# A change to a kernel

A Trainium2 kernel in raw Bass. Each change is traced through the code before it is run; then its result is given, and at the end why.

## The inputs

From the reference program:

~~~python
D_MODEL = 1024
BATCH = 1
SEQ = 512
DEPTH = 2
CHUNK = 64
N_META = 16
META_PAD = CHUNK - N_META
N_A_LAYERS = DEPTH // 2
N_B_LAYERS = DEPTH - N_A_LAYERS
ROPE_THETA = 10000.0
NORM_EPS = 1e-6
NEG_INF = -1e30
RET_HEADS = 4
RET_QK_DIM = D_MODEL // RET_HEADS
RET_V_DIM = 2 * RET_QK_DIM
RET_QK_WIDTH = RET_HEADS * RET_QK_DIM
RET_VAL_WIDTH = RET_HEADS * RET_V_DIM
RET_IN_WIDTH = 2 * RET_QK_WIDTH + 2 * RET_VAL_WIDTH
SWA_HEAD_DIM = 64
SWA_Q_HEADS = D_MODEL // SWA_HEAD_DIM
SWA_KV_HEADS = 4
SWA_GROUP = SWA_Q_HEADS // SWA_KV_HEADS
SWA_WINDOW = 128
WINDOW_CHUNKS = SWA_WINDOW // CHUNK
KV_WIDTH = SWA_KV_HEADS * SWA_HEAD_DIM
N_GROUPS = 4
EXPERTS_PER_GROUP = 4
N_EXPERTS = N_GROUPS * EXPERTS_PER_GROUP
EXPERT_FF = 256
TOP_K_INNER = 2
kernel_name = "yoco_retention_swa_sink_hier_moe"
_drawn_inputs = setup_inputs
def setup_inputs(seed: int = 0) -> dict:
    key = jax.random.key(seed)
    ks = jax.random.split(key, 24)
    f32 = jnp.float32
    def nrm(k, shape, fan_in):
        return jax.random.normal(k, shape, f32) * (fan_in ** -0.5)
    def gain(k, shape):
        return 1.0 + 0.02 * jax.random.normal(k, shape, f32)
    return {
        "x": jax.random.normal(ks[0], (BATCH, SEQ, D_MODEL), f32),
        "meta_tokens": jax.random.normal(ks[1], (N_META, D_MODEL), f32),
        "ret_norm": gain(ks[2], (N_A_LAYERS, D_MODEL)),
        "ret_w_in": nrm(ks[3], (N_A_LAYERS, D_MODEL, RET_IN_WIDTH), D_MODEL),
        "ret_w_out": nrm(ks[4], (N_A_LAYERS, RET_VAL_WIDTH, D_MODEL), RET_VAL_WIDTH),
        "kv_norm": gain(ks[5], (D_MODEL,)),
        "kv_w": nrm(ks[6], (D_MODEL, 2 * KV_WIDTH), D_MODEL),
        "kv_b": 0.02 * jax.random.normal(ks[7], (2 * KV_WIDTH,), f32),
        "swa_norm": gain(ks[8], (N_B_LAYERS, D_MODEL)),
        "swa_w_q": nrm(ks[9], (N_B_LAYERS, D_MODEL, SWA_Q_HEADS * SWA_HEAD_DIM), D_MODEL),
        "swa_b_q": 0.02 * jax.random.normal(ks[10], (N_B_LAYERS, SWA_Q_HEADS * SWA_HEAD_DIM), f32),
        "swa_sinks": 0.5 * jax.random.normal(ks[11], (N_B_LAYERS, SWA_Q_HEADS), f32),
        "swa_w_o": nrm(ks[12], (N_B_LAYERS, SWA_Q_HEADS * SWA_HEAD_DIM, D_MODEL), SWA_Q_HEADS * SWA_HEAD_DIM),
        "swa_b_o": 0.02 * jax.random.normal(ks[13], (N_B_LAYERS, D_MODEL), f32),
        "moe_norm": gain(ks[14], (DEPTH, D_MODEL)),
        "moe_w_group": nrm(ks[15], (DEPTH, D_MODEL, N_GROUPS), D_MODEL),
        "moe_w_router": nrm(ks[16], (DEPTH, D_MODEL, N_EXPERTS), D_MODEL),
        "moe_w_gate": nrm(ks[17], (DEPTH, N_EXPERTS, D_MODEL, EXPERT_FF), D_MODEL),
        "moe_w_up": nrm(ks[18], (DEPTH, N_EXPERTS, D_MODEL, EXPERT_FF), D_MODEL),
        "moe_w_down": nrm(ks[19], (DEPTH, N_EXPERTS, EXPERT_FF, D_MODEL), EXPERT_FF),
        "final_norm": gain(ks[20], (D_MODEL,)),
    }
def setup_inputs(seed=0):
    import zlib
    import numpy as np
    out = dict(_drawn_inputs(seed))
    spreads = {}
    factors = {'kv_norm': 6.954,
     'swa_norm': 7.414,
     'swa_b_q': 5.684,
     'swa_sinks': 8.0,
     'final_norm': 8.7,
     'kv_b': 3.83,
     'swa_b_o': 8.0}
    for name, (base, spread) in spreads.items():
        noise = np.random.default_rng([zlib.crc32(name.encode()), seed]).standard_normal(out[name].shape)
        drawn = base * np.exp(spread * noise) if base else spread * noise
        out[name] = __import__('jax').numpy.asarray(drawn.astype(out[name].dtype))
    for name, factor in factors.items():
        out[name] = (out[name] * factor).astype(out[name].dtype)
    return out
~~~

## The kernel

This version passes the check below. Parts that the changes do not touch are left out, as marked.

~~~python
import numpy as np
from contextlib import ExitStack
import concourse.bass as bass
from concourse import mybir
D = 1024
KT = D // 128
SEQ, N_META, CHUNK = 512, 16, 64
POS = N_META + SEQ
NT = SEQ // 128
META = NT
HALF = POS // 2
HEADS, QK, VD = 4, 256, 512
SHORT = 2 * N_META
KV_HEADS, HD = 4, 64
GROUPS, PER_GROUP = 4, 4
EXPERTS = GROUPS * PER_GROUP
FF = 256
EPS = 1e-6
BLK = 32
# ... lines 20 to 28 stand in the diff
        out.append([("single", singles + i) for i in range(4 - 2 * n)] + [("pair", pairs + i) for i in range(n)])
        pairs, singles = pairs + n, singles + 4 - 2 * n
    return out
PASSES = passes()
# ... lines 33 to 38 left out
def last_use(slot):
    return max(pass_of("single", j) for j in range(slot, EXPERTS, W_SLOTS))
def width(kind):
    return PAIR if kind == "pair" else BLK
def row_groups(k):
    groups, at = [], 0
    for kind in ("single", "pair"):
        units = [j for name, j in PASSES[k] if name == kind]
        if units:
            w, first = width(kind), units[0] * width(kind) + (SINGLES if kind == "single" else 0)
            groups.append((slice(at, at + w * len(units)), slice(first, first + w * len(units))))
            at += w * len(units)
# ... lines 51 to 60 stand in the diff
C_ID, C_ONE, C_512, C_TRI = 0, 128, 256, 384
C_REV, C_THR, C_VALID, C_NH, C_EPS, C_NUM, C_NUMB = (
# ... lines 63 to 69 stand in the diff
def tables():
# ... lines 71 to 81 left out
    c[:, C_VALID:C_VALID + 5] = 1.0
# ... lines 83 to 88 stand in the diff
    r[:, 0:POS], r[:, POS:2 * POS] = np.cos(ang), np.sin(ang)
# ... lines 90 to 99 left out
    for t in range(5):
        pos = np.arange(128, dtype=f) + (0 if t == META else N_META + 128 * t)
# ... lines 102 to 116 left out
        self.full, self.free = full, free
        self.total = [0] * 8
        self.at = {}
    def phase(self, order, rounds=1):
        per = [sum(1 for _, b in order if b == k) for k in range(8)]
        seen = list(self.total)
        for name, b in order:
            assert name not in self.at, name
            self.at[name] = (b, seen[b], per[b])
            seen[b] += 1
        self.total = [self.total[k] + rounds * per[k] for k in range(8)]
        return list(self.total)
# ... lines 129 to 134 left out
    def wait_full(self, eng, name, i=0):
        b, n, per = self.at[name]
        eng.wait_ge(self.full[b], i * per + (n + 1))
    def wait_read(self, eng, name, i=0):
        b, n, per = self.at[name]
        eng.wait_ge(self.free[b], i * per + (n + 1))
class Steps:
    def __init__(self, eng, sem):
        self.eng, self.sem, self.n, self.i, self.per, self.off = eng, sem, 0, None, 0, 0
# ... lines 144 to 150 left out
    def done(self, ins):
        ins.then_inc(self.sem, 1)
        if self.i is None:
            self.n += 1
        else:
            self.off += 1
    def wait(self):
        self.eng.wait_ge(self.sem, self.count())
# ... lines 159 to 161 left out
def build(nc, a, out):
    F, I, R = mybir.dt.float32, mybir.dt.int32, mybir.dt.float32r
    ALU, ACT, AX = mybir.AluOpType, mybir.ActivationFunctionType, mybir.AxisListType
    X = AX.X
    ctx = ExitStack()
    with ctx:
        def sem(name):
            return ctx.enter_context(nc.semaphore(name))
        def sb(name, shape, dt=F):
            return ctx.enter_context(nc.sbuf_tensor(name, shape, dt))
        def col0(t):
            return 0 if t == META else N_META + 128 * t
        def rows(t):
            return N_META if t == META else 128
        con = sb("con", [128, NCONST])
        ident, ones, mean512, tri = (con[:, c:c + 128] for c in (C_ID, C_ONE, C_512, C_TRI))
        gains = sb("gains", [128, 5, KT])
        G_RET, G_KV, G_SWA, G_MOE = 0, 1, 2, (3, 4)
        wr = sb("wr", [128, 2, KT, 20])
        h = sb("h", [128, 5, D])
        ss, var, rstd = sb("ss", [128, 5]), sb("var", [128, 5]), sb("rstd", [128, 5])
# ... lines 183 to 188 stand in the diff
                  ("xT", [128, KT, POS]),
                  ("arena", [128, ARENA]),
                  ("short", [128, 2 * KT * (SHORT + N_META)]))
        with ExitStack() as first:
            ring, xT, arena, short = (first.enter_context(nc.sbuf_tensor(n, shape, F)) for n, shape in shared)
# ... lines 194 to 201 left out
        down_rows = sb("down_rows", [128, 2, D])
# ... lines 203 to 217 left out
        cv = Carve()
        ret_xn = cv(5, D)
        cv.at = 0
# ... lines 221 to 249 left out
        cv = Carve()
# ... lines 251 to 257 stand in the diff
        cv.at = 22048
# ... lines 259 to 261 left out
        lg = small[:, SMALL - 100:SMALL].rearrange("p (t e) -> p t e", t=5)
# ... lines 263 to 273 stand in the diff
        xn = cv(5, D)
        gu_rows = arena[:, 23932:23932 + KT * 512]
        cv = Carve()
# ... lines 277 to 290 left out
        cv = Carve()
        fo = cv(NT, D)
# ... lines 293 to 298 stand in the diff
        kv_in, o_in, q_in = sem("w_kv_in"), sem("w_o_in"), [sem(f"w_q_in{c}") for c in range(2)]
        x_in = [sem(f"x_in_{t}") for t in range(5)]
        piece_in = [[sem(f"w_piece_in{n}_{m}") for m in range(4)] for n in range(2)]
        hi_made, lo_made, x_hi_made, x_lo_made, y_hi_made, y_split = (sem(n) for n in (
            "w_hi_made", "w_lo_made", "x_hi_made", "x_lo_made", "y_hi_made", "y_split"))
        short_made = sem("short_tile_made")
        o_summed, sq_summed = sem("outputs_summed"), sem("squares_summed")
# ... lines 306 to 308 left out
        MOE_TILES = [[0, 1, META, 2, 3], [0, 1, 2, 3]]
        A, B, C, E = 0, 2, 4, 6
        def norm_plan(tag, tiles, pairs=4):
# ... lines 312 to 323 left out
        t_blocks, t_blocks_end = {}, {}
# ... lines 325 to 331 stand in the diff
            for b in (2, 3):
# ... lines 333 to 361 left out
        def pair(b):
# ... lines 363 to 365 left out
        def sigs(names, tag):
            return {n: sem(f"{n}{tag}") for n in names.split()}
# ... lines 368 to 376 stand in the diff
            "swa_tables_in", "k_rotated", "V_ready", "VX_zeroed", "VX_ready"))
        kv_x_ready = sem("kv_features_ready")
        q_rot, m_ready, p_exp, snk_exp, p_scaled, first_parts_used, k_padded, bo_added = (sem(n) for n in (
            "q_rotated", "max_ready", "p_exp", "sink_exp", "p_scaled", "first_parts_used", "k_padded", "bo_added"))
        wo_b_in = sem("w_o_b_in")
        fin_done, s_out, fin_in = sem("final_done"), sem("out_stored"), sem("final_gain_in")
# ... lines 383 to 389 stand in the diff
        def by_row(w):
# ... lines 391 to 424 left out
        def flat(ap):
            return ap.rearrange("p a b -> p (a b)")
        def view(at, *shape):
            v = small[:, at:at + int(np.prod(shape))]
            if len(shape) == 1:
                return v
            names = "abc"[:len(shape)]
            return v.rearrange(f"p ({' '.join(names)}) -> p {' '.join(names)}", **dict(zip(names[1:], shape[1:])))
        sizes = dict(MASK=96, T1=5, TOP=5, EQ=20, OHG=20, EG=20, SEL=20, M1=5, M2=5, OH1=20, OH2=20, DX=5,
                     MA=80, MB=80, W1=5, W2=5, PRE=96, N_=16, D_=16, Z16=16, ID=16, PP=17, S_=16, OWN=16, SPAN=32, LEFT=16,
                     IL=16, CL2=32, CL=16, THR=18, WT=18, CA=16, CC=16, G64=16, HB=16, POSN=80, PC=80, DBL=80, SLOT=10,
                     LOOK=10, PLACE=10, PL=10, WE=10, GF=10, EO=16, XO=16, FREE=16, DIF=16, ET=64, CMP=512)
# ... lines 437 to 448 stand in the diff
            return t_blocks[l][b] + (k // 2 if b in (2, 3) else k) + 1
        def round_full(eng, l, b, k):
            eng.wait_ge(full[b], round_count(l, b, k))
# ... lines 452 to 458 stand in the diff
            at = 0
# ... lines 460 to 497 left out
        def _(sp):
# ... lines 499 to 531 left out
            def first_weights(l, ready):
# ... lines 533 to 552 stand in the diff
                    gate_up_weights(l, j, e, cond=wanted)
# ... lines 554 to 560 stand in the diff
                for k in range(ROUNDS):
# ... lines 562 to 564 left out
                    round_full(sp, l, gu_bank(k), k)
# ... lines 566 to 585 stand in the diff
# ... lines 586 to 588 left out
                        sp.dma_start(dst, src).then_inc(s_swat, 16)
            experts(0, attention_loads)
            sp.wait_ge(mo[0]["gathered3"], 32)
            sp.dma_start(ring[:, W_Q[1]], a["w_q"][1]).then_inc(q_in[1], 16)
# ... lines 593 to 599 stand in the diff
                sp.wait_ge(mo[1][f"y_out{j}"], results_stored(ROUNDS - 2 - j))
            sp.dma_start(fin_g, a["final_norm"].partition_broadcast(128)).then_inc(fin_in, 16)
            for t in range(NT):
                sp.wait_ge(fin_done, t + 1)
                sp.dma_start(out[0, 128 * t:128 * t + 128, :], fo[:, t, :]).then_inc(s_out, 16)
            sp.wait_ge(s_out, 16 * NT)
        @block.tensor
        def _(pe):
            mm = nc.tensor.matmul
# ... lines 609 to 769 left out
            def experts(l):
                m, tiles = mo[l], MOE_TILES[l]
# ... lines 772 to 787 left out
                fl.wait_free(pe, f"LG{l}")
# ... lines 789 to 794 stand in the diff
                mm(ps[:, 2, 0:n + 16], tri, masks(l)[:, 0:n + 16], start=True, stop=False)
# ... lines 796 to 799 left out
# ... lines 800 to 817 stand in the diff
                                                   xg[:, k % 2, 128 * c:128 * c + 128], ident)
                    last.then_inc(full[B_ROWS], 1)
# ... lines 820 to 836 left out
                def down_project(k):
                    weights_arrived(pe, down_in, down_again, l, k)
                    round_read(pe, l, B_HID, k)
                    for n, b in enumerate((B_YA, B_YB)):
# ... lines 841 to 846 left out
                        last.then_inc(full[b], 1)
                def late_weights(n):
# ... lines 849 to 852 left out
                    nc.tensor.transpose(ps[:, 4, 0:r], late_hot[n % 2][0:r], ident[0:r, 0:r]).then_inc(full[4], 1)
# ... lines 854 to 859 stand in the diff
# ... lines 860 to 996 left out
        def _(act):
            def squares(tiles, sig, junk, ready, only=None):
                for n, t in enumerate(tiles):
                    if only is not None and t != only:
                        continue
                    ready(t)
                    r = rows(t)
                    if n:
                        act.wait_ge(sig["sq_done"], n)
                    nc.scalar.activation(junk[0:r], h[0:r, t, :], ACT.Square,
                                         accum_out=ss[0:r, t:t + 1]).then_inc(sig["sq_done"], 1)
# ... lines 1008 to 1090 left out
            for n in (2, 3):
                out_chunk_used(act, n - 2)
# ... lines 1093 to 1108 stand in the diff
                    if k >= 2:
# ... lines 1110 to 1112 left out
                def load_rows(k):
                    if k < ROUNDS:
                        if k >= 2:
                            round_full(act, l, B_ROWS, k - 2)
                        for place, src in row_groups(k):
                            act.dma_start(xg[place, k % 2, :], slot_rows[src, :]).then_inc(m[f"x_in{k % 2}"], 16)
# ... lines 1119 to 1133 left out
                def late_weights(t):
                    name = f"OT{l}_{t}"
# ... lines 1136 to 1152 stand in the diff
                results_of(ROUNDS - 1)
            def after_retention(t):
                for hf in range(2):
                    fl.wait_read(act, f"W{hf}_4" if t == META else f"W{hf}_{'01' if t < 2 else '23'}")
            experts(0, after_retention)
            def query_features(n, t):
# ... lines 1159 to 1163 left out
                for k in range(KT):
                    last = nc.scalar.activation(xT[:, k, c], ps[:, b + k // 4, 128 * (k % 4):128 * (k % 4) + 128], ACT.Copy,
                                                scale=gains[:, G_SWA, k:k + 1])
# ... lines 1167 to 1213 left out
        def _(dve):
# ... lines 1215 to 1364 left out
            def experts(l):
                m, tiles, nt = mo[l], MOE_TILES[l], 5 - l
# ... lines 1367 to 1373 left out
                fl.wait_full(dve, f"LG{l}")
                if l == 0:
                    step.wait()
                    V_.tensor_copy(lg[0:N_META, META, :], ps[0:N_META, 6, 20 * META:20 * META + 20])
                V_.tensor_copy(flat(lg[:, 0:NT, :]), ps[:, 6, 0:20 * NT]).then_inc(free[6], 1)
                fl.wait_read(dve, f"LG{l}")
# ... lines 1380 to 1385 stand in the diff
                def over4(x):
                    return x.unsqueeze(2).to_broadcast([128, nt, 4])
                def first_max(src, top, eq, one):
                    step(V_.tensor_reduce(top, src, X, ALU.max))
                    step(V_.tensor_tensor(eq, src, over4(top), ALU.is_ge))
                    step(V_.tensor_tensor(eq, eq, rev, ALU.mult))
# ... lines 1392 to 1405 stand in the diff
                    step.done(V_.tensor_tensor(v(at, nt, 4, 4), v(OHG, nt, 4).unsqueeze(3).to_broadcast([128, nt, 4, 4]),
                                               v(oh, nt, 4).unsqueeze(2).to_broadcast([128, nt, 4, 4]), ALU.mult))
# ... lines 1408 to 1417 stand in the diff
                step(V_.tensor_tensor(v(W2, nt), v(W1, nt), v(DX, nt), ALU.mult))
                fl.wait_full(dve, f"RK{l}")
                count = ps[:, 2, 16 * nt:16 * nt + 16]
                def c16(x, n):
                    return x.unsqueeze(2).to_broadcast([128, 16, n])
                def each16(x):
                    return x.unsqueeze(1).to_broadcast([128, 16, 16])
                num = con[:, C_NUM:C_NUM + 16]
                passed = v(CMP, 16, THRESH)
                step(V_.tensor_tensor(passed, c16(count, THRESH),
# ... lines 1428 to 1442 stand in the diff
                step.done(V_.tensor_copy(span[:, 0, :], P0))
# ... lines 1444 to 1467 left out
                step(V_.scalar_tensor_tensor(v(CC, 16), v(CC, 16), float(BLK), v(HB, 16), ALU.mult, ALU.add))
# ... lines 1469 to 1477 stand in the diff
                step(V_.tensor_tensor(v(PC, nt, 16), v(PC, nt, 16), v(DBL, nt, 16), ALU.add))
                for at in (MA, MB):
                    step.done(V_.tensor_tensor(v(at, nt, 16), v(at, nt, 16), v(PC, nt, 16), ALU.mult))
                step.wait()
# ... lines 1482 to 1486 left out
                step.wait()
# ... lines 1488 to 1490 left out
                step(V_.tensor_tensor(look, look, wt.unsqueeze(1).to_broadcast([128, 10, 18]), ALU.mult))
# ... lines 1492 to 1524 stand in the diff
                step.done(V_.scalar_tensor_tensor(chosen(WE), chosen(PLACE), float(LATE), chosen(W1), ALU.is_lt, ALU.mult))
                step(V_.scalar_tensor_tensor(chosen(GF), chosen(PLACE), float(LATE), chosen(PLACE), ALU.is_lt, ALU.mult))
                V_.tensor_copy(slot_g[:, :, 0:nt], chosen(GF)).then_inc(m["gather_ready"], 1)
# ... lines 1528 to 1537 left out
                def widen(k):
                    round_full(dve, l, B_ROWS, k)
                    for g in range(2):
                        last = gained(xgT[:, k % 2], 0, g, G_MOE[l], 0, 128)
                    last.then_inc(free[B_ROWS], 1)
# ... lines 1543 to 1548 left out
                def results_of(k):
                    j = k % 2
                    round_full(dve, l, B_YB, k)
# ... lines 1552 to 1558 stand in the diff
# ... lines 1559 to 1738 left out
        def _(pool):
# ... lines 1740 to 1767 left out
# ... lines 1768 to 1782 stand in the diff
# ... lines 1783 to 1842 left out
        heads.append(np.stack([_pieces(x) for x in (qk, *vg)]))
# ... lines 1844 to 1870 left out
~~~

## The check

Each version is built for the chip and then run in the instruction-level simulator with its race detector on. The run must end, and the outputs must be finite and agree with the reference within bounds. A version can fail by a data race, a semaphore race, a deadlock, NaN or inf, wrong values, a read of memory that it has not written, or a refusal by the build. The simulator fills memory that was never written with NaN and refuses most reads of bytes that still belong to an earlier tile.

## Change 1, to the kernel above

~~~diff
--- before.py
+++ after.py
@@ -20,9 +20,10 @@
 PAIR = 2 * BLK
 RING = 3
 W_SLOTS = 6
-ROWS_SLOT = 3
-GUESSED = [4, 5, 0, 1, 2]
-PAIRS_IN_PASS = (2, 1, 2, 1, 1, 2, 2, 1, 0, 2, 2, 0)
+ROWS_SLOT = 5
+GUESSED = [0, 1, 2, 3, 4]
+GATHERED = 3
+PAIRS_IN_PASS = (2, 2, 0, 2, 1, 2, 2, 1, 0, 2, 2, 0)
 def passes():
     out, pairs, singles = [], 0, 0
     for n in PAIRS_IN_PASS:
@@ -51,10 +52,14 @@
     return groups
 def groups_until(k, first):
     return 16 * sum(len(row_groups(p)) for p in range(first, k + 1) if p % 2 == k % 2)
+def first_slot(k):
+    (_, slots), = row_groups(k)
+    return slots.start
 def most_blocks(tokens):
     return max((2 * tokens + (BLK - 1) * m) // BLK for m in range(2, EXPERTS + 1))
 assert most_blocks(POS) <= 3 * EXPERTS and ROUNDS % 2 == 0
-assert PASSES[0] == [("pair", 0), ("pair", 1)] and PASSES[-1] == [("single", EXPERTS - 4 + n) for n in range(4)]
+assert PASSES[:2] == [[("pair", 2 * k + n) for n in range(2)] for k in range(2)]
+assert PASSES[2] == [("single", n) for n in range(4)] and PASSES[-1] == [("single", EXPERTS - 4 + n) for n in range(4)]
 assert all(pass_of("pair", j) < pass_of("single", j) for j in range(EXPERTS))
 assert all(pass_of("single", j - W_SLOTS) < pass_of("pair", j) for j in range(W_SLOTS, EXPERTS))
 THRESH = (POS - 1) // BLK + 1
@@ -63,7 +68,8 @@
     512, 516, 533, 538, 543, 544, 560)
 C_IOTA = 576
 C_DECAY = C_IOTA + 128
-NCONST = C_DECAY + HEADS * N_META
+C_TOKEN = C_DECAY + HEADS * N_META
+NCONST = C_TOKEN + 5
 ENC_D, ENC_H = 16384, 4096
 NRT = 2 * POS + HEADS * POS
 NST = 5 * 32 * 3 + 512
@@ -83,6 +89,7 @@
     c[N_META:, C_VALID + META] = 0.0
     c[:, C_NH:C_NH + 5] = -0.5
     c[:, C_EPS] = EPS
+    c[:, C_TOKEN:C_TOKEN + 5] = np.arange(128)[:, None] + 128 * np.arange(5)[None, :]
     r = np.zeros((128, NRT), f)
     inv = (f(10000.0) ** (-np.arange(128, dtype=f) / f(128))).astype(f)
     ang = np.arange(POS, dtype=f)[None, :] * inv[:, None]
@@ -183,6 +190,7 @@
         e_of = sb("e_of", [128, 2, 4, EXPERTS], I)
         slot_i = sb("slot_i", [128, 2, 5], I)
         slot_g = sb("slot_g", [128, 2, 5], I)
+        token_i = sb("token_i", [128, 2, GATHERED], I)
         ps = ctx.enter_context(nc.psum_tensor("ps", [128, 8, 512], F))
         ARENA = 29440
         shared = (("ring", [128, RING, KT * 512]),
@@ -251,7 +259,8 @@
         gu_arena = cv(2, KT * 512)
         down_arena = cv(5, 2, D)
         yo = cv(2, D)
-        logit_f = arena[:, cv.at:cv.at + POS]
+        LOGITS = cv.at
+        logit_f = arena[:, LOGITS:LOGITS + POS]
         th, hid1, hid = cv(2, FF), cv(FF), cv(2, FF)
         hidT = cv(2, 128)
         next_junk = arena[:, cv.at - 1536:cv.at - 1536 + D]
@@ -263,11 +272,13 @@
         moe_junk = [first_junk, yo[:, 0, :]]
         x_words = xT[:, :, :].rearrange("p k c -> p (k c)")
         xg = x_words[:, 0:2 * D].rearrange("p (n c) -> p n c", n=2)
-        one_hot = xg[:, 1, 0:640].rearrange("p (t s) -> p t s", t=5)
         xgT = x_words[:, 2 * D:4 * D].rearrange("p (n k c) -> p n k c", n=2, k=KT)
+        hot_in = (x_words[:, 3 * D:3 * D + 640], arena[:, LOGITS:LOGITS + 640], arena[:, LOGITS - 2 * D:LOGITS - 2 * D + 640])
+        one_hot = [x.rearrange("p (t s) -> p t s", t=5) for x in hot_in]
         cv.at = 5 * D + KT * POS
-        gat_at = {0: 14336, 1: 16384, 2: 27392, 3: 10240}
-        gat = [(x_words[:, 0:2 * D] if t == META else arena[:, gat_at[t]:gat_at[t] + 2 * D]).rearrange("p (n c) -> p n c", n=2)
+        gat_at = {1: 16384, 2: 27392, 3: 10240}
+        gat = [down_rows if t == 0 else
+               (x_words[:, 0:2 * D] if t == META else arena[:, gat_at[t]:gat_at[t] + 2 * D]).rearrange("p (n c) -> p n c", n=2)
                for t in range(5)]
         late_w = short[:, 0:POS]
         cv.at = 23932
@@ -293,6 +304,7 @@
         fin_g = cv(D)
         slot_rows = nc.dram_tensor("slot_rows", (SLOTS, D), F).ap()
         slot_out = nc.dram_tensor("slot_out", (LATE, D), F).ap()
+        token_rows = nc.dram_tensor("token_rows", (POS, D), F).ap()
         full = [sem(f"bank_full{b}") for b in range(8)]
         free = [sem(f"bank_free{b}") for b in range(8)]
         fl = Fills(full, free)
@@ -325,7 +337,7 @@
         def moe_plan(l):
             fl.phase([(f"m{l}_{t}", 2 * (n % 2)) for n, t in enumerate(MOE_TILES[l])])
             fl.phase([(f"LT{l}_{t}", 4 + n % 2) for n, t in enumerate(MOE_TILES[l])])
-            fl.phase([(f"LG{l}", 6), (f"RK{l}", 2), (f"X0_{l}", 0)])
+            fl.phase([(f"LG{l}", 6), (f"RK{l}", 2)])
             t_blocks[l] = list(fl.total)
             for b in (0, 5, 6, 7):
                 fl.total[b] += ROUNDS
@@ -368,9 +380,12 @@
         nrm = {k: sigs("sq_done var_done rstd_done xn_done", k) for k in ("_r", "_m0", "_s", "_m1", "_f")}
         q_ready, k_ready, gt_done, squared, y_ready, wo_used = (sem(n) for n in (
             "q_ready", "k_ready", "gate_tanh_done", "squared", "y_ready", "w_out_used"))
-        mo = [sigs("eg_in eg_out d_in d_out mask_ready eb_ready slot_ready scattered "
+        mo = [sigs("exp_in exp_out mask_ready eb_ready slot_ready scattered "
                    "tanh_done y_out0 y_out1 x_in0 x_in1 "
                    "gathered0 gathered1 gathered2 gathered3 gathered4 gath_used gather_ready late_ready", f"_{l}") for l in range(2)]
+        hot_ready, tokens_made, tokens_read, rows_stored = (sem(n) for n in (
+            "hot_ready", "tokens_made", "tokens_read", "rows_stored"))
+        rows_gathered = [sem(f"rows_gathered{k}") for k in range(GATHERED)]
         gu_in, down_in = ([sem(f"{n}{s}") for s in range(W_SLOTS)] for n in ("gate_up_in", "down_in"))
         gu_again, down_again = sem("gate_up_again_in"), sem("down_again_in")
         s_swat, kr_ready, V_ready, VX_zero, VX_ready = (sem(n) for n in (
@@ -383,7 +398,7 @@
         dsem = {k: sem(f"dve_steps_{k}") for k in ("retention", "attention")}
         dsem_m = [sem(f"dve_steps_moe{l}") for l in range(2)]
         def gu(k):
-            return {0: ring[:, 0], 1: gu_arena[:, 0], 2: gu_arena[:, 1], 3: gu_rows, 4: ring[:, 1], 5: ring[:, 2]}[k % W_SLOTS]
+            return {0: ring[:, 0], 1: gu_arena[:, 0], 2: gu_arena[:, 1], 3: ring[:, 2], 4: ring[:, 1], 5: gu_rows}[k % W_SLOTS]
         def down(k):
             s = k % W_SLOTS
             return down_rows if s == ROWS_SLOT else down_arena[:, s - (s > ROWS_SLOT)]
@@ -437,12 +452,13 @@
         ends = np.cumsum([0] + list(sizes.values())).tolist()
         (_, T1, TOP, EQ, OHG, EG, SEL, M1, M2, OH1, OH2, DX, MA, MB, W1, W2, PRE, N_, D_, Z16, ID, PP, S_, OWN, SPAN, LEFT,
          IL, CL2, CL, THR, WT, CA, CC, G64, HB, POSN, PC, DBL, SLOT, LOOK, PLACE, PL, WE, GF, EO, XO, FREE, DIF, ET, CMP) = ends[:-1]
-        G44 = POSN
+        G44, FIRST, SHIFT = POSN, GF, PL
         late_hot = [view(CMP + 128 * n, 128) for n in range(2)]
         late_second = view(CMP + 256, 128)
         assert ends[-1] <= SMALL - 100, ends[-1]
         block = ctx.enter_context(nc.Block())
         B_ROWS, B_HID, B_YA, B_YB = 0, 5, 6, 7
+        B_TOKENS = (4, 5, 7)
         def gu_bank(k):
             return 2 + k % 2
         def round_count(l, b, k):
@@ -452,7 +468,7 @@
         def round_read(eng, l, b, k):
             eng.wait_ge(free[b], round_count(l, b, k))
         def rows_loaded(k):
-            return groups_until(k, 1)
+            return groups_until(k, GATHERED)
         def results_stored(k):
             return groups_until(k, 0)
         def tiles_of(k):
@@ -533,20 +549,20 @@
                 for j in ready:
                     ready[j]()
                     gate_up_weights(l, j, j)
-                rest = [j for j in (0, 1, 2, 4, 5) if j not in ready]
+                rest = [j for j in GUESSED if j not in ready]
                 for j in rest[:2]:
                     gate_up_weights(l, j, j)
                 for j in range(2):
                     down_weights(l, j, j)
                 for j in rest[2:]:
                     gate_up_weights(l, j, j)
-                for j in (2, 4, 5):
+                for j in (2, 3, 4):
                     down_weights(l, j, j)
             def experts(l, beside=lambda k: None):
                 def expert_of(j):
                     return number_of(sp, l, 0, j, EXPERTS - 1), number_of(sp, l, 2, j, 1)
                 sp.wait_ge(mo[l]["eb_ready"], 1)
-                for j in sorted(GUESSED):
+                for j in GUESSED:
                     guess_arrived(sp, gu_in, l, j)
                     guess_arrived(sp, down_in, l, j)
                     e, wanted = expert_of(j)
@@ -554,7 +570,6 @@
                     down_weights(l, j, e, cond=wanted)
                 e, wanted = expert_of(ROWS_SLOT)
                 sp.wait_ge(mo[l]["scattered"], 16 * 2 * (5 - l))
-                fl.wait_full(sp, f"X0_{l}")
                 gate_up_weights(l, ROWS_SLOT, e, cond=wanted)
                 down_weights(l, ROWS_SLOT, e, cond=wanted)
                 chosen = {}
@@ -566,20 +581,20 @@
                     for j in following:
                         e, wanted = chosen[j]
                         gate_up_weights(l, j, e, cond=wanted)
-                    beside(k)
                     if k:
                         round_full(sp, l, B_YB, k - 1)
                         for kind, j in PASSES[k - 1]:
                             if kind == "single" and j + W_SLOTS < EXPERTS:
                                 e, wanted = chosen[j + W_SLOTS]
                                 down_weights(l, j + W_SLOTS, e, cond=wanted)
+                    beside(k)
             def chunk_used(n):
                 return lambda: out_chunk_used(sp, n)
-            first_weights(0, {4: chunk_used(2), 5: lambda: None, 0: chunk_used(3)})
+            first_weights(0, {4: chunk_used(2), 3: lambda: None, 0: chunk_used(3)})
             def attention_loads(k):
-                if k == last_use(4):
+                if k == last_use(4) + 1:
                     sp.dma_start(ring[:, W_KV], a["w_kv"][0]).then_inc(kv_in, 16)
-                if k == last_use(5):
+                if k == last_use(3):
                     sp.dma_start(ring[:, W_Q[0]], a["w_q"][0]).then_inc(q_in[0], 16)
                 if k == ROUNDS - 1:
                     for dst, src in ((stab, a["t_swa"]), (sink_b, a["swa_sinks"][0].partition_broadcast(128)),
@@ -593,7 +608,7 @@
             fl.wait_full(sp, f"KV{TILES5[-1]}")
             sp.dma_start(ring[:, W_O], a["w_o"][0]).then_inc(o_in, 16)
             sp.dma_start(flat(wo_b), a["w_o"][1]).then_inc(wo_b_in, 16)
-            first_weights(1, {5: lambda: fl.wait_full(sp, f"Qa{NT - 1}"), 0: lambda: fl.wait_full(sp, f"Qb{NT - 1}"),
+            first_weights(1, {3: lambda: fl.wait_full(sp, f"Qa{NT - 1}"), 0: lambda: fl.wait_full(sp, f"Qb{NT - 1}"),
                               1: lambda: fl.wait_full(sp, f"WO{NT - 1}")})
             experts(1)
             for j in range(2):
@@ -789,6 +804,10 @@
                 for t in tiles:
                     last = logits_to_tokens(t)
                 last.then_inc(full[6], 1)
+                def constant_products(n):
+                    for _ in range(n):
+                        mm(ps[:, B_YB, :], ident, con[:, 0:512], start=True, stop=True)
+                constant_products(5)
                 n = EXPERTS * (5 - l)
                 pe.wait_ge(m["mask_ready"], 1)
                 nt = len(tiles)
@@ -800,18 +819,24 @@
                 last.then_inc(full[2], 1)
                 for t in tiles[-2:]:
                     fl.wait_read(pe, f"LT{l}_{t}")
-                for _ in range(9):
-                    mm(ps[:, 4, :], ident, con[:, 0:512], start=True, stop=True)
-                pe.wait_ge(m["slot_ready"], 2)
-                for c in range(2):
+                def tokens_of(k):
+                    pe.wait_ge(hot_ready, GATHERED * l + k + 1)
                     for i, t in enumerate(tiles):
-                        last = mm(ps[:, c, :], one_hot[0:rows(t), t, :], xn[0:rows(t), t, 512 * c:512 * c + 512],
+                        last = mm(ps[:, B_TOKENS[k], 0:1], one_hot[k][0:rows(t), t, :], con[0:rows(t), C_TOKEN + t:C_TOKEN + t + 1],
                                   start=(i == 0), stop=(i == len(tiles) - 1))
-                last.then_inc(full[0], 1)
+                    last.then_inc(tokens_made, 1)
+                constant_products(5)
+                tokens_of(0)
+                constant_products(3)
+                tokens_of(1)
+                constant_products(1)
                 all_read(pe, t_blocks[l])
                 def rows_to_features(k):
+                    if k < GATHERED:
+                        pe.wait_ge(rows_gathered[k], 16 * (l + 1))
+                    else:
+                        pe.wait_ge(m[f"x_in{k % 2}"], rows_loaded(k))
                     if k:
-                        pe.wait_ge(m[f"x_in{k % 2}"], rows_loaded(k))
                         round_read(pe, l, B_ROWS, k - 1)
                     for c in range(KT):
                         last = nc.tensor.transpose(ps[:, c // 4, 128 * (c % 4):128 * (c % 4) + 128],
@@ -854,6 +879,7 @@
                 rows_to_features(0)
                 gate_up(0)
                 rows_to_features(1)
+                tokens_of(2)
                 for k in range(1, ROUNDS):
                     gate_up(k)
                     hidden_to_features(k - 1)
@@ -1093,16 +1119,26 @@
                 out_weights(n)
             def experts(l, ready):
                 m = mo[l]
-                squares(MOE_TILES[l], nrm[f"_m{l}"], moe_junk[l], ready)
-                for t in MOE_TILES[l]:
+                def store_rows(n):
+                    t = MOE_TILES[l][n]
+                    act.wait_ge(nrm[f"_m{l}"]["xn_done"], n + 1)
+                    act.dma_start(token_rows[128 * t:128 * t + rows(t), :], xn[0:rows(t), t, :]).then_inc(rows_stored, 16)
+                for n, t in enumerate(MOE_TILES[l]):
+                    squares(MOE_TILES[l], nrm[f"_m{l}"], moe_junk[l], ready, t)
+                    if n == 2:
+                        for early in range(3):
+                            store_rows(early)
+                for n, t in enumerate(MOE_TILES[l]):
+                    if n + 3 < len(MOE_TILES[l]):
+                        store_rows(n + 3)
                     b = fl.bank(f"LT{l}_{t}")
                     fl.wait_full(act, f"LT{l}_{t}")
                     nc.scalar.activation(logit_f[0:20, col0(t):col0(t) + rows(t)], ps[0:20, b, 0:rows(t)], ACT.Copy)\
                         .then_inc(free[b], 1)
-                act.wait_ge(m["eg_in"], 1)
-                nc.scalar.activation(view(EG, 5 - l, 4), view(EG, 5 - l, 4), ACT.Exp).then_inc(m["eg_out"], 1)
-                act.wait_ge(m["d_in"], 1)
-                nc.scalar.activation(view(DX, 5 - l), view(DX, 5 - l), ACT.Exp).then_inc(m["d_out"], 1)
+                act.wait_ge(m["exp_in"], 1)
+                nc.scalar.activation(view(EG, 5 - l, 4), view(EG, 5 - l, 4), ACT.Exp).then_inc(m["exp_out"], 1)
+                act.wait_ge(m["exp_in"], 2)
+                nc.scalar.activation(view(DX, 5 - l), view(DX, 5 - l), ACT.Exp).then_inc(m["exp_out"], 1)
                 def tanh_of(k):
                     b = gu_bank(k)
                     round_full(act, l, b, k)
@@ -1136,17 +1172,29 @@
                     fl.wait_full(act, name)
                     nc.scalar.activation(late_w[:, col0(t):col0(t) + rows(t)], ps[:, 4, 0:rows(t)], ACT.Copy)\
                         .then_inc(free[4], 1)
-                fl.wait_full(act, f"X0_{l}")
-                nc.scalar.activation(xg[:, 0, :], flat(ps[:, 0:2, :]), ACT.Copy).then_inc(free[0], 1)
-                act.wait_ge(m["scattered"], 16 * 2 * (5 - l))
-                load_rows(1)
+                def tokens_of(k):
+                    act.wait_ge(tokens_made, GATHERED * l + k + 1)
+                    nc.scalar.activation(token_i[:, l, k:k + 1], ps[:, B_TOKENS[k], 0:1], ACT.Copy).then_inc(tokens_read, 1)
+                def first_features():
+                    round_full(act, l, B_ROWS, 0)
+                    for c in range(KT):
+                        last = nc.scalar.activation(xgT[:, 0, c, :], ps[:, c // 4, 128 * (c % 4):128 * (c % 4) + 128], ACT.Copy,
+                                                    scale=gains[:, G_MOE[l], c:c + 1])
+                    last.then_inc(free[B_ROWS], 1)
+                tokens_of(0)
+                tokens_of(1)
+                first_features()
                 tanh_of(0)
-                load_rows(2)
+                tokens_of(2)
                 for k in range(1, ROUNDS):
-                    load_rows(k + 2)
+                    if k > 1:
+                        load_rows(k + 2)
                     hidden_of(k - 1)
                     tanh_of(k)
                     results_of(k - 1)
+                    if k == 1:
+                        act.wait_ge(m["scattered"], 16 * 2 * (5 - l))
+                        load_rows(k + 2)
                     if k - 3 in range(len(MOE_TILES[l])):
                         late_weights(MOE_TILES[l][k - 3])
                 hidden_of(ROUNDS - 1)
@@ -1380,6 +1428,8 @@
                 g, e = lg[:, 0:nt, 0:GROUPS], lg[:, 0:nt, GROUPS:20]
                 ge = e.rearrange("p t (g e) -> p t g e", g=GROUPS)
                 step.done(V_.memset(masks(l)[:, 16 * nt:16 * nt + 16], 0.0))
+                step.done(V_.memset(view(Z16, 16), 0.0))
+                step.done(V_.memset(view(PP, 17)[:, 0:1], 0.0))
                 rev = con[:, C_REV:C_REV + 4].unsqueeze(1).to_broadcast([128, nt, 4])
                 def v(at, *shape):
                     return view(at, *shape)
@@ -1392,14 +1442,14 @@
                     step(V_.tensor_reduce(v(T1, nt), eq, X, ALU.max))
                     step(V_.tensor_tensor(one, eq, over4(v(T1, nt)), ALU.is_equal))
                 first_max(g, v(TOP, nt), v(EQ, nt, 4), v(OHG, nt, 4))
-                V_.tensor_tensor(v(EG, nt, 4), g, over4(v(TOP, nt)), ALU.subtract).then_inc(m["eg_in"], 1)
+                V_.tensor_tensor(v(EG, nt, 4), g, over4(v(TOP, nt)), ALU.subtract).then_inc(m["exp_in"], 1)
                 g4 = v(G44, nt, 4, 4)
                 step(V_.tensor_tensor(g4, ge, v(OHG, nt, 4).unsqueeze(3).to_broadcast([128, nt, 4, 4]), ALU.mult))
                 step(V_.tensor_reduce(v(SEL, nt, 4), g4.rearrange("p t g e -> p t e g"), X, ALU.add))
                 first_max(v(SEL, nt, 4), v(M1, nt), v(EQ, nt, 4), v(OH1, nt, 4))
                 step(V_.scalar_tensor_tensor(v(SEL, nt, 4), v(OH1, nt, 4), -1e30, v(SEL, nt, 4), ALU.mult, ALU.add))
                 first_max(v(SEL, nt, 4), v(M2, nt), v(EQ, nt, 4), v(OH2, nt, 4))
-                V_.tensor_tensor(v(DX, nt), v(M2, nt), v(M1, nt), ALU.subtract).then_inc(m["d_in"], 1)
+                V_.tensor_tensor(v(DX, nt), v(M2, nt), v(M1, nt), ALU.subtract).then_inc(m["exp_in"], 1)
                 if l == 0:
                     step(V_.tensor_tensor(v(OHG, nt, 4), v(OHG, nt, 4), over4(con[:, C_VALID:C_VALID + nt]), ALU.mult))
                 for at, oh in ((MA, OH1), (MB, OH2)):
@@ -1408,10 +1458,10 @@
                 step.wait()
                 V_.tensor_tensor(masks(l)[:, 0:16 * nt], v(MA, 16 * nt), v(MB, 16 * nt), ALU.add)\
                     .then_inc(m["mask_ready"], 1)
-                dve.wait_ge(m["eg_out"], 1)
+                dve.wait_ge(m["exp_out"], 1)
                 step(V_.tensor_reduce(v(T1, nt), v(EG, nt, 4), X, ALU.add))
                 step(V_.reciprocal(v(TOP, nt), v(T1, nt)))
-                dve.wait_ge(m["d_out"], 1)
+                dve.wait_ge(m["exp_out"], 2)
                 step(V_.tensor_scalar(v(T1, nt), v(DX, nt), 1.0, None, ALU.add))
                 step(V_.reciprocal(v(T1, nt), v(T1, nt)))
                 step(V_.tensor_tensor(v(W1, nt), v(TOP, nt), v(T1, nt), ALU.mult))
@@ -1428,15 +1478,48 @@
                                       con[:, C_THR:C_THR + THRESH].unsqueeze(1).to_broadcast([128, 16, THRESH]), ALU.is_gt))
                 pos = v(POSN, nt, 16)
                 V_.tensor_copy(pos, ps[:, 2, 0:16 * nt].rearrange("p (t e) -> p t e", e=16)).then_inc(free[2], 1)
-                step.done(V_.tensor_reduce(v(N_, 16), passed, X, ALU.add))
-                step.done(V_.memset(v(Z16, 16), 0.0))
                 step(V_.tensor_reduce(v(D_, 16), passed[:, :, 1:THRESH:2], X, ALU.add))
                 P0, P1 = v(PP, 17)[:, 0:16], v(PP, 17)[:, 1:17]
-                step.done(V_.memset(v(PP, 17)[:, 0:1], 0.0))
                 step(V_.tensor_tensor_scan(v(ID, 16), v(D_, 16), v(Z16, 16), 0.0, ALU.add, ALU.add))
                 step(V_.tensor_scalar(P1, v(ID, 16), float(EXPERTS), None, ALU.min))
-                step(V_.tensor_tensor(v(D_, 16), P1, P0, ALU.subtract))
-                step.done(V_.tensor_scalar(v(G64, 16), v(D_, 16), float(PAIR), None, ALU.mult))
+                def per_expert(x):
+                    return x.unsqueeze(1).to_broadcast([128, nt, 16])
+                fl.wait_read(dve, f"RK{l}")
+                step.done(V_.tensor_tensor(v(D_, 16), P1, P0, ALU.subtract))
+                step(V_.scalar_tensor_tensor(v(PC, nt, 16), per_expert(P0), float(PAIR), pos, ALU.mult, ALU.add))
+                step(V_.tensor_scalar(v(G64, 16), v(D_, 16), float(PAIR), None, ALU.mult))
+                step(V_.tensor_tensor(v(DBL, nt, 16), pos, per_expert(v(G64, 16)), ALU.is_ge))
+                step(V_.scalar_tensor_tensor(v(PC, nt, 16), v(DBL, nt, 16), float(ENC_D), v(PC, nt, 16), ALU.mult, ALU.add))
+                first_place, in_pairs = v(FIRST, 2, 5), v(CMP + 16 * THRESH, 2, nt, 16)
+                for n, at in enumerate((MA, MB)):
+                    step.done(V_.tensor_tensor(in_pairs[:, n], v(at, nt, 16), v(PC, nt, 16), ALU.mult))
+                step.wait()
+                for n in range(2):
+                    step.done(V_.tensor_reduce(first_place[:, n, 0:nt], in_pairs[:, n], X, ALU.add))
+                step.wait()
+                iota = con[:, C_IOTA:C_IOTA + 128]
+                def slots_of_pass(k, where):
+                    for t in range(nt):
+                        step.done(V_.tensor_scalar(one_hot[k][:, t, :], iota, where[:, 0, t:t + 1], None, ALU.is_equal))
+                    step.wait()
+                    for t in range(nt):
+                        last = V_.scalar_tensor_tensor(one_hot[k][:, t, :], iota, where[:, 1, t:t + 1], one_hot[k][:, t, :],
+                                                       ALU.is_equal, ALU.add)
+                    last.then_inc(hot_ready, 1)
+                slots_of_pass(0, first_place)
+                eo, xo, dif, table = v(EO, 16), v(XO, 16), v(DIF, 16), v(ET, 4, 16)
+                step(V_.tensor_reduce(v(N_, 16), passed, X, ALU.add))
+                match = v(CMP, 16, 16)
+                shifted = v(SHIFT, 2, 5)
+                step.done(V_.tensor_scalar(shifted[:, :, 0:nt], first_place[:, :, 0:nt], -float(first_slot(1)), None, ALU.add))
+                step(V_.tensor_tensor(match, each16(P1), c16(num, 16), ALU.is_le))
+                step(V_.tensor_reduce(eo, match, X, ALU.add))
+                step.done(V_.tensor_scalar(table[:, 2, :], eo, float(EXPERTS), None, ALU.is_lt))
+                step.done(V_.tensor_scalar(table[:, 0, :], eo, float(EXPERTS - 1), None, ALU.min))
+                step(V_.tensor_tensor(v(OWN, W_SLOTS), eo[:, 0:W_SLOTS], num[:, 0:W_SLOTS], ALU.not_equal))
+                step(V_.tensor_tensor(table[:, 2, 0:ROWS_SLOT], table[:, 2, 0:ROWS_SLOT], v(OWN, W_SLOTS)[:, 0:ROWS_SLOT], ALU.mult))
+                V_.tensor_copy(e_of[:, l, 0:3:2, :], table[:, 0:3:2, :]).then_inc(m["eb_ready"], 1)
+                slots_of_pass(1, shifted)
                 step(V_.scalar_tensor_tensor(v(S_, 16), v(D_, 16), -2.0, v(N_, 16), ALU.mult, ALU.add))
                 span = v(SPAN, 2, 16)
                 step(V_.tensor_tensor(v(OWN, 16), v(S_, 16), v(D_, 16), ALU.is_le))
@@ -1469,9 +1552,6 @@
                 step.done(V_.tensor_scalar(v(CA, 16), P0, float(PAIR), float(-ENC_D), ALU.mult, ALU.add))
                 step(V_.tensor_tensor(v(CC, 16), v(CC, 16), v(G64, 16), ALU.subtract))
                 step.done(V_.tensor_tensor(v(CA, 16), v(CA, 16), v(CC, 16), ALU.subtract))
-                def per_expert(x):
-                    return x.unsqueeze(1).to_broadcast([128, nt, 16])
-                fl.wait_read(dve, f"RK{l}")
                 step(V_.tensor_tensor(v(DBL, nt, 16), pos, per_expert(v(G64, 16)), ALU.is_lt))
                 step.done(V_.tensor_tensor(v(PC, nt, 16), pos, per_expert(v(CC, 16)), ALU.add))
                 step(V_.tensor_tensor(v(DBL, nt, 16), v(DBL, nt, 16), per_expert(v(CA, 16)), ALU.mult))
@@ -1492,33 +1572,18 @@
                 step(V_.tensor_reduce(v(LOOK, 10), look, X, ALU.add))
                 step(V_.scalar_tensor_tensor(v(PLACE, 10), v(SLOT, 10), float(ENC_D), v(LOOK, 10), ALU.add, ALU.add))
                 V_.tensor_copy(slot_i[:, :, 0:nt], v(PLACE, 2, 5)[:, :, 0:nt]).then_inc(m["slot_ready"], 1)
-                iota = con[:, C_IOTA:C_IOTA + 128]
-                for t in range(nt):
-                    step.done(V_.tensor_scalar(one_hot[:, t, :], iota, v(PLACE, 2, 5)[:, 0, t:t + 1], None, ALU.is_equal))
-                step.wait()
-                for t in range(nt):
-                    last = V_.scalar_tensor_tensor(one_hot[:, t, :], iota, v(PLACE, 2, 5)[:, 1, t:t + 1], one_hot[:, t, :],
-                                                   ALU.is_equal, ALU.add)
-                last.then_inc(m["slot_ready"], 1)
-                match = v(CMP, 16, 16)
-                eo, xo, dif, table = v(EO, 16), v(XO, 16), v(DIF, 16), v(ET, 4, 16)
-                step(V_.tensor_tensor(match, each16(P1), c16(num, 16), ALU.is_le))
-                step(V_.tensor_reduce(eo, match, X, ALU.add))
+                step(V_.tensor_scalar(v(SHIFT, 10), v(PLACE, 10), -float(first_slot(2)), None, ALU.add))
+                slots_of_pass(2, shifted)
                 step.done(V_.tensor_scalar(v(FREE, 16), v(CL, 16), -1.0, 1.0, ALU.mult, ALU.add))
-                step.done(V_.tensor_tensor(dif, xo, num, ALU.add))
-                step.done(V_.tensor_scalar(table[:, 2, :], eo, float(EXPERTS), None, ALU.is_lt))
-                step.done(V_.tensor_scalar(table[:, 0, :], eo, float(EXPERTS - 1), None, ALU.min))
-                step(V_.tensor_tensor(v(OWN, W_SLOTS), eo[:, 0:W_SLOTS], num[:, 0:W_SLOTS], ALU.not_equal))
+                step(V_.tensor_tensor(dif, xo, num, ALU.add))
                 step(V_.tensor_tensor(match, each16(v(IL, 16)), c16(dif, 16), ALU.is_le))
-                for guessed in (slice(0, ROWS_SLOT), slice(ROWS_SLOT + 1, W_SLOTS)):
-                    step.done(V_.tensor_tensor(table[:, 2, guessed], table[:, 2, guessed], v(OWN, W_SLOTS)[:, guessed], ALU.mult))
                 step(V_.tensor_reduce(xo, match, X, ALU.add))
                 step.done(V_.tensor_tensor(dif, xo, eo, ALU.subtract))
                 step.done(V_.tensor_scalar(table[:, 1, :], xo, float(EXPERTS - 1), None, ALU.min))
                 step(V_.scalar_tensor_tensor(v(HB, 16), xo, float(EXPERTS), v(FREE, 16), ALU.is_lt, ALU.mult))
                 step(V_.tensor_tensor(dif, dif, v(HB, 16), ALU.mult))
                 step(V_.tensor_scalar(table[:, 3, :], dif, 0.0, None, ALU.not_equal))
-                V_.tensor_copy(e_of[:, l], table).then_inc(m["eb_ready"], 1)
+                V_.tensor_copy(e_of[:, l, 1:4:2, :], table[:, 1:4:2, :]).then_inc(m["eb_ready"], 1)
                 def chosen(at):
                     return v(at, 2, 5)[:, :, 0:nt]
                 step.done(V_.tensor_scalar(v(PL, 10), v(PLACE, 10), -float(LATE), None, ALU.add))
@@ -1552,7 +1617,6 @@
                     if k >= 2:
                         dve.wait_ge(m[f"y_out{j}"], results_stored(k - 2))
                     V_.tensor_copy(yo[:, j, 512:1024], ps[:, B_YB, :]).then_inc(free[B_YB], 1)
-                widen(0)
                 widen(1)
                 hidden(0)
                 for k in range(1, ROUNDS):
@@ -1768,15 +1832,27 @@
             def experts(l):
                 m, tiles = mo[l], MOE_TILES[l]
                 deviations(tiles, nrm[f"_m{l}"])
+                def gather_rows(k):
+                    pool.wait_ge(tokens_read, GATHERED * l + k + 1)
+                    if k == 0:
+                        pool.wait_ge(rows_stored, 16 * (5 * l + len(tiles)))
+                    if k == 2:
+                        round_full(pool, l, B_ROWS, 0)
+                    G.indirect_dma_start(xg[:, k % 2, :], None, token_rows,
+                                         bass.IndirectOffsetOnAxis(token_i[:, l, k:k + 1], 0)).then_inc(rows_gathered[k], 16)
+                gather_rows(0)
+                gather_rows(1)
                 pool.wait_ge(m["slot_ready"], 1)
                 if l == 0:
                     pool.wait_ge(s_zeroed, 32 * HEADS)
-                for t in tiles:
+                for n, t in enumerate(tiles):
+                    if n == 2:
+                        gather_rows(2)
                     r = rows(t)
                     for c in range(2):
                         G.indirect_dma_start(slot_rows, bass.IndirectOffsetOnAxis(slot_i[0:r, c, t:t + 1], 0),
                                              xn[0:r, t, :], None).then_inc(m["scattered"], 16)
-                pool.wait_ge(m["eb_ready"], 1)
+                pool.wait_ge(m["eb_ready"], 2)
                 def single_of(j):
                     return number_of(pool, l, 1, j, EXPERTS - 1), number_of(pool, l, 3, j, 1)
                 def singles_weights(load, arrived, k, chosen):
~~~

### Trace

1. Hunks in order.
- Constants: `ROWS_SLOT = 5`, `GUESSED = [0..4]`, `GATHERED = 3`, new pass list, `first_slot`, asserts.
- `C_TOKEN` adds 5 columns to `con`; `token_i` is new SBUF; `token_rows` is new DRAM.
- `one_hot` becomes three buffers: `x_words` at 3D, `arena` at LOGITS, `arena` at LOGITS-2D. `gat[0]` becomes `down_rows`.
- Fill `X0_l` goes. Semaphores become `exp_in/out`, `hot_ready`, `tokens_made`, `tokens_read`, `rows_stored`, `rows_gathered`.
- `gu` swaps slots 3 and 5. `FIRST` aliases GF, `SHIFT` aliases PL, `B_TOKENS = (4, 5, 7)`. `rows_loaded` counts from 3.
- SP: weight order, `beside` moved, load passes changed. PE: constant products on bank 7, `tokens_of`, gathered-row waits. ACT: row stores, `tokens_of`, `first_features`. DVE: early pair places, `eb_ready` twice. Pool: `gather_rows`.

2. Pass list. Pairs per pass 2,2,0,2,1,2,2,1,0,2,2,0 sum to 16. Singles: pass 2 has 0-3, pass 4 has 4,5, pass 7 has 6,7, pass 8 has 8-11, pass 11 has 12-15. Pair 6 is in pass 4 before single 6 in pass 7; pair 11 in 7 before 8; pair 15 in 10 before 11. For the slot assert, single 0 (pass 2) precedes pair 6 (4), single 5 (4) precedes pair 11 (7), single 9 (8) precedes pair 15 (10). Every assert holds. Passes 1 and 2 each have one row group, so `first_slot` unpacks.

3. Does a ring load hit a slot still in use? `gu(3)` is now `ring[:, 2]` and is used by singles 3, 9, 15, so `last_use(3)` is 11. W_Q[0] went to the place of old slot 5, also `ring[:, 2]`, and is loaded at k=11 after `round_full(sp, l, gu_bank(k), k)`. Slot 4's last single is 10 in pass 8; W_KV loads at 9. Both close.

4. Down buffers. `down_arena` indexes 0-4 now belong to slots 0-4. Old `gat_at[0] = 14336` would be index 3, slot 3, live until pass 11; hence `gat[0] = down_rows`, slot 5, last single 11 in pass 8. `gat_at[1]` is index 4, now slot 4, last used in pass 8 as well. The previous list also finished singles 10 and 11 in pass 8, so neither target is freed later than before.

5. `gu_rows` lies over `xn`. The removed `X0` wait guarded PE's product over `xn`, which is gone. The new reader is the ACT store. SP waits `scattered` at 16*2*(5-l); Pool issues those scatters after `gather_rows(0)`, which waited `rows_stored` at 80 (l=0) or 144 (l=1), the full totals. The wait on `scattered` therefore covers the stores too.

6. `one_hot[0]` is `xgT[:, 1]`: DVE's `widen(1)` rewrites it after `round_full(B_ROWS, 1)`, behind PE's token products. `one_hot[1]`, 640 wide, covers `th` (512) and 128 of `hid1`; ACT's `tanh_of(0)` follows `tokens_of(1)`, whose `tokens_made` wait proves PE's read, and `hidden(0)` follows the tanh. Its old contents, `logit_f`, were read by PE before the LG fill that DVE waits on. `one_hot[2]` is `yo[:, 0, 0:640]`; `results_of(0)` needs bank fills that PE issues after `tokens_of(2)`.

7. PSUM. Bank 7 receives constant products before `all_read`. Could an older reader remain? LG exists only after `xn`, which needs `h` finished from the preceding projection; that projection's reads precede the squares through `ready(t)`. Banks 4 and 5: PE waits `LT` reads of the last two tiles. ACT reads bank 7 column 0 in `tokens_of(2)`; PE's next bank-7 write is `down_project(0)`, behind `round_read(B_HID, 0)`, and ACT reaches `hidden_of(0)` after that read, its queue being strict FIFO by the Trainium skill's PSUM page. Bank 5: `hidden_to_features(0)` needs the tanh, later on ACT than `tokens_of(1)`.

8. Counts on bank 0. Dropping `X0` removes one full and one free increment together with the fill. Round 0 is freed by ACT's `first_features` and round 1 by DVE; PE waits the former before round 1, so the two increments are ordered. `exp_in` reaches 1 then 2 from DVE alone, `exp_out` from ACT alone.

9. Row loads. `load_rows(3)` runs at k=1 after `scattered` and `round_full(1)`, then 4 at k=2. `groups_until(k, 3)` counts passes 3 on. Gathers 0-2 use one semaphore each, 16*(l+1). Gather 2 overwrites `xg[:, 0]` after `round_full(pool, l, B_ROWS, 0)`.

10. Values. Token value is p + 128t; META gives 512-527, inside 528 rows. `PC = 64*P0 + pos`, plus 16384 when `pos >= G64`; the old code gave pos + 64*P0 for the same case. Pass 1 subtracts 128. Unmatched slots sum to 0 and fetch row 0, finite and unused. META partitions from 16 up would match slot 0, but PE uses `0:rows(t)`.

11. DVE scratch. `in_pairs` starts at CMP+272 and takes 160: 432 of 512. `match` overwrites `passed` after the stepped `N_` reduction. Z16 and PP zeros are written earlier and stepped. D_ is done before G64 reads it, because PC's step waits the count. SHIFT and GF are rewritten by DVE after their readers, with many instructions between. Whether left-out lines touch EO or ET cannot be seen.

12. `e_of`: rows 0,2 at the first `eb_ready`, rows 1,3 at the second. SP reads rows 0 and 2; Pool waits 2. The later write is to disjoint rows.

13. Cycle? Pool's scatter of tile 2 waits gather 2, then `tokens_read` 3, then ACT's `tanh_of(0)`, then PE's `gate_up(0)`, whose slots 0 and 1 SP loads before its `scattered` wait. PE's `tokens_of(2)` needs DVE's pass-2 places, which need no later PE work. ACT's row stores wait `xn_done` 3 after the third squares; tile 2's `xn` must not need later squares. The per-tile `ready(t)` and `sq_done` counts fit that; the norm lines are left out. The squares that the fourth and fifth stores need are all earlier on ACT. No cycle closes.

14. Legality: ACT copies fp32 PSUM to int32 SBUF; Pool's gather touches DRAM and SBUF only. Added space is 44 bytes.

15. The riskiest new access is ACT's token read in bank 7, closed by `round_read(B_HID, 0)` before `down_project(0)`. The unseen norm order and scratch lines leave residual doubt. No printed line gives a fault; a pass is forecast.

Verdict before the run: it passes the check (chance of passing: 77 in 100).

### Result

The version passed the check. It also gave the right result on a Trainium2 chip.

## Why change 1 passed

A near version failed with a semaphore race:

~~~text
SemaphoreRace: PE (I-4129) waits for semaphore $219 rows_gathered >= 16, which can be met by Pool (I-9526) (incremented it to 16) and also by Pool (I-9530) (incremented it to 32): on hardware the wait may pass after either.
~~~

From that version to this one (the hunks that bear on the fault; 4 others are left out):

~~~diff
--- before.py
+++ after.py
@@ -381,9 +381,10 @@
         q_ready, k_ready, gt_done, squared, y_ready, wo_used = (sem(n) for n in (
             "q_ready", "k_ready", "gate_tanh_done", "squared", "y_ready", "w_out_used"))
-        mo = [sigs("eg_in eg_out d_in d_out mask_ready eb_ready slot_ready scattered "
+        mo = [sigs("exp_in exp_out mask_ready eb_ready slot_ready scattered "
                    "tanh_done y_out0 y_out1 x_in0 x_in1 "
                    "gathered0 gathered1 gathered2 gathered3 gathered4 gath_used gather_ready late_ready", f"_{l}") for l in range(2)]
-        hot_ready, tokens_made, tokens_read, rows_stored, rows_gathered = (sem(n) for n in (
-            "hot_ready", "tokens_made", "tokens_read", "rows_stored", "rows_gathered"))
+        hot_ready, tokens_made, tokens_read, rows_stored = (sem(n) for n in (
+            "hot_ready", "tokens_made", "tokens_read", "rows_stored"))
+        rows_gathered = [sem(f"rows_gathered{k}") for k in range(GATHERED)]
         gu_in, down_in = ([sem(f"{n}{s}") for s in range(W_SLOTS)] for n in ("gate_up_in", "down_in"))
         gu_again, down_again = sem("gate_up_again_in"), sem("down_again_in")
@@ -833,5 +834,5 @@
                 def rows_to_features(k):
                     if k < GATHERED:
-                        pe.wait_ge(rows_gathered, 16 * (GATHERED * l + k + 1))
+                        pe.wait_ge(rows_gathered[k], 16 * (l + 1))
                     else:
                         pe.wait_ge(m[f"x_in{k % 2}"], rows_loaded(k))
@@ -1839,5 +1840,5 @@
                         round_full(pool, l, B_ROWS, 0)
                     G.indirect_dma_start(xg[:, k % 2, :], None, token_rows,
-                                         bass.IndirectOffsetOnAxis(token_i[:, l, k:k + 1], 0)).then_inc(rows_gathered, 16)
+                                         bass.IndirectOffsetOnAxis(token_i[:, l, k:k + 1], 0)).then_inc(rows_gathered[k], 16)
                 gather_rows(0)
                 gather_rows(1)
~~~

The place where it could most easily break is the pair of gathers that Pool issues back to back: `gather_rows(0)` and `gather_rows(1)` have no wait on each other's completion. In the near version both incremented the single `rows_gathered`, and PE waited for `16 * (GATHERED * l + k + 1)`. The message shows the outcome: PE's wait for 16 could be met by one Pool DMA taking the semaphore to 16 and also by another taking it to 32. By that count 16 is `k = 0` and 32 is `k = 1` with `l = 0`, so these are gathers 0 and 1 of the first layer; the message itself gives only instruction ids and values.

The passing version has `rows_gathered = [sem(f"rows_gathered{k}") for k in range(GATHERED)]`, and PE waits `pe.wait_ge(rows_gathered[k], 16 * (l + 1))`. Each semaphore then has one increment per layer. The second layer's comes only after `tokens_read`, which ACT raises after PE's second-layer `tokens_made`, and PE raises that behind its first-layer wait in program order.

The deciding rule is in the message, and the Trainium skill's DMA page agrees: two DMAs in flight on one semaphore can fill each other's count, so a wait for the first one's count does not show which of them has landed; here each gather gets its own semaphore. The merging of `eg_in` and `d_in` into `exp_in` is safe because DVE alone raises it, in order.

The trace in hindsight. The forecast was right. Step 9 decided it: "Gathers 0-2 use one semaphore each, 16*(l+1)", though it did not say that gathers 0 and 1 are in flight together. Step 8 closed the merged `exp_in` and `exp_out`.

Step 11 is right that "SHIFT and GF are rewritten by DVE after their readers, with many instructions between", but distance is no ordering: what orders the rewrites is that readers and rewrites stand in DVE's one in-order queue with `step` waits in between.

Step 7's "needs `h` finished", step 13's "the norm lines are left out" and step 11's scratch doubt rested on left-out lines; the simulator pass settles those for the simulator, and the chip run gave the right result.

To carry over. When a change issues several DMAs without waiting for each to complete, check that no two in flight raise the semaphore on which a consumer waits for the first one's count.
